# Strassen-Winograd form of the FFN down projection, with weight sums staged in DRAM during the mixer

A Trainium2 kernel in Tile, reviewed for correctness before it was run.

## The reference

~~~python
import jax, jax.numpy as jnp
from jax import lax
import numpy as np
D_MODEL = 1024
BATCH = 1
SEQ = 512
DEPTH = 1
N_BRANCH = 4
BRANCH_W = D_MODEL // N_BRANCH
N_GROUPS = 4
GROUP_W = BRANCH_W // N_GROUPS
SHORTCONV_K = 3
GLA_CHUNK = 64
GLA_RANK = 16
GLA_TAU = 16.0
SGU_CHUNK = 128
LRU_CONV_K = 4
LRU_C = 8.0
N_MEM = 256
XA_HEADS = 4
XA_HEAD_DIM = D_MODEL // XA_HEADS
D_FF = ((8 * D_MODEL // 3 + 127) // 128) * 128
FFN_CONV_K = 3
N_NORMS = 7
EPS = 1e-6
IN_WIDTHS = (BRANCH_W, BRANCH_W, BRANCH_W,
             BRANCH_W, BRANCH_W, BRANCH_W, BRANCH_W, GLA_RANK,
             BRANCH_W, BRANCH_W,
             BRANCH_W, BRANCH_W)
D_IN = sum(IN_WIDTHS)
SPLIT_POINTS = tuple(int(v) for v in np.cumsum(IN_WIDTHS)[:-1])
kernel_name = 'hybrid_gated_parallel_mixer_trunk'
def rms_norm(x, g):
    xf = x.astype(jnp.float32)
    y = xf * lax.rsqrt(jnp.mean(xf * xf, axis=-1, keepdims=True) + EPS)
    return (y * g.astype(jnp.float32)).astype(x.dtype)
def layer_norm(x, g, b):
    xf = x.astype(jnp.float32)
    mu = jnp.mean(xf, axis=-1, keepdims=True)
    var = jnp.mean(jnp.square(xf - mu), axis=-1, keepdims=True)
    y = (xf - mu) * lax.rsqrt(var + EPS) * g.astype(jnp.float32) + b.astype(jnp.float32)
    return y.astype(x.dtype)
def causal_dwconv(x, w, b=None):
    k = w.shape[0]
    y = lax.conv_general_dilated(
        x, w[:, None, :].astype(x.dtype), window_strides=(1,), padding=[(k - 1, 0)],
        dimension_numbers=('NWC', 'WIO', 'NWC'), feature_group_count=x.shape[-1])
    if b is not None:
        y = y + b.astype(x.dtype)
    return y
def shortconv_branch(bg, cg, xin, conv_w):
    return bg * causal_dwconv(cg * xin, conv_w)
def gla_branch(q, k, v, r, a_lr, w_alpha, b_alpha, norm_g):
    bsz, s, _ = q.shape
    n = s // GLA_CHUNK
    def heads(t):
        return t.astype(jnp.float32).reshape(bsz, n, GLA_CHUNK, N_GROUPS, GROUP_W)
    qh = heads(q) * (GROUP_W ** -0.5)
    kh, vh = heads(k), heads(v)
    glog = jax.nn.log_sigmoid((a_lr @ w_alpha + b_alpha).astype(jnp.float32)) / GLA_TAU
    gcum = jnp.cumsum(heads(glog), axis=2)
    g_last = gcum[:, :, -1]
    q_dec = qh * jnp.exp(gcum)
    k_dec = kh * jnp.exp(-gcum)
    causal = jnp.tril(jnp.ones((GLA_CHUNK, GLA_CHUNK), dtype=bool))
    scores = jnp.where(causal, jnp.einsum('bnihd,bnjhd->bnhij', q_dec, k_dec), 0.0)
    o_intra = jnp.einsum('bnhij,bnjhv->bnihv', scores, vh)
    k_to_end = kh * jnp.exp(g_last[:, :, None] - gcum)
    kv = jnp.einsum('bnjhd,bnjhv->bnhdv', k_to_end, vh)
    def step(state, inp):
        decay, kv_n = inp
        return jnp.exp(decay)[..., None] * state + kv_n, state
    init = jnp.zeros((bsz, N_GROUPS, GROUP_W, GROUP_W), jnp.float32)
    _, s_prev = lax.scan(step, init, (jnp.moveaxis(g_last, 1, 0), jnp.moveaxis(kv, 1, 0)))
    s_prev = jnp.moveaxis(s_prev, 0, 1)
    o = o_intra + jnp.einsum('bnihd,bnhdv->bnihv', q_dec, s_prev)
    o = o * lax.rsqrt(jnp.mean(o * o, axis=-1, keepdims=True) + EPS)
    o = o.reshape(bsz, s, BRANCH_W) * norm_g.astype(jnp.float32)
    return o.astype(q.dtype) * jax.nn.silu(r)
def sgu_branch(u, v, ln_g, ln_b, w_s, b_s):
    bsz, s, _ = v.shape
    n = s // SGU_CHUNK
    vn = layer_norm(v, ln_g, ln_b).reshape(bsz, n, SGU_CHUNK, N_GROUPS, GROUP_W)
    mask = jnp.tril(jnp.ones((SGU_CHUNK, SGU_CHUNK), dtype=w_s.dtype))
    mixed = jnp.einsum('gij,bnjgc->bnigc', w_s * mask, vn) + b_s.T[:, :, None]
    return u * mixed.reshape(bsz, s, BRANCH_W)
def rglru_branch(xr, gate, conv_w, conv_b, w_a, b_a, w_x, b_x, lam):
    bsz, s, _ = xr.shape
    xc = causal_dwconv(xr, conv_w, conv_b)
    xg = xc.reshape(bsz, s, N_GROUPS, GROUP_W)
    r = jax.nn.sigmoid(jnp.einsum('bsgi,gio->bsgo', xg, w_a).reshape(bsz, s, BRANCH_W) + b_a)
    i = jax.nn.sigmoid(jnp.einsum('bsgi,gio->bsgo', xg, w_x).reshape(bsz, s, BRANCH_W) + b_x)
    log_a = -LRU_C * r.astype(jnp.float32) * jax.nn.softplus(-lam.astype(jnp.float32))
    a = jnp.exp(log_a)
    mult = jnp.sqrt(-jnp.expm1(2.0 * log_a))
    bx = mult * (i * xc).astype(jnp.float32)
    def combine(lft, rgt):
        a1, b1 = lft
        a2, b2 = rgt
        return a1 * a2, a2 * b1 + b2
    _, h = lax.associative_scan(combine, (a, bx), axis=1)
    return h.astype(xr.dtype) * jax.nn.gelu(gate)
def hybrid_mixer(h, w_in, sc_conv_w, gla_w_alpha, gla_b_alpha, gla_norm_g,
                 sgu_ln_g, sgu_ln_b, sgu_w, sgu_b,
                 lru_conv_w, lru_conv_b, lru_w_a, lru_b_a, lru_w_x, lru_b_x, lru_lambda,
                 w_gate, b_gate, w_branch, w_mix_out):
    bsz, s, _ = h.shape
    proj = h @ w_in
    (a_b, a_c, a_x, q, k, v, r, a_lr, su, sv, rx, rg) = jnp.split(proj, SPLIT_POINTS, axis=-1)
    ya = shortconv_branch(a_b, a_c, a_x, sc_conv_w)
    yb = gla_branch(q, k, v, r, a_lr, gla_w_alpha, gla_b_alpha, gla_norm_g)
    yc = sgu_branch(su, sv, sgu_ln_g, sgu_ln_b, sgu_w, sgu_b)
    yd = rglru_branch(rx, rg, lru_conv_w, lru_conv_b, lru_w_a, lru_b_a, lru_w_x, lru_b_x, lru_lambda)
    y_stack = jnp.stack([ya, yb, yc, yd], axis=2)
    branch = jnp.einsum('bskc,kcd->bskd', y_stack, w_branch)
    gates = jax.nn.sigmoid((h @ w_gate).reshape(bsz, s, N_BRANCH, D_MODEL) + b_gate)
    merged = jnp.sum(gates * branch, axis=2)
    return merged @ w_mix_out
def cross_attention(h, mem_n, wq, wkv, wo):
    bsz, s, _ = h.shape
    m = mem_n.shape[1]
    q = (h @ wq).reshape(bsz, s, XA_HEADS, XA_HEAD_DIM)
    k, v = jnp.split(mem_n @ wkv, 2, axis=-1)
    k = k.reshape(bsz, m, XA_HEADS, XA_HEAD_DIM)
    v = v.reshape(bsz, m, XA_HEADS, XA_HEAD_DIM)
    sc = jnp.einsum('bshd,bmhd->bhsm', q, k).astype(jnp.float32) * (XA_HEAD_DIM ** -0.5)
    p = jax.nn.softmax(sc, axis=-1).astype(v.dtype)
    o = jnp.einsum('bhsm,bmhd->bshd', p, v).reshape(bsz, s, D_MODEL)
    return o @ wo
def conv_ffn(h, w_up, conv_w, conv_b, w_down):
    up = causal_dwconv(h @ w_up, conv_w, conv_b)
    g, val = jnp.split(up, 2, axis=-1)
    return (jax.nn.gelu(g) * val) @ w_down
def setup_inputs(seed: int = 0) -> dict:
    key = jax.random.key(seed)
    ks = iter(jax.random.split(key, 40))
    L, D, W, G, C = DEPTH, D_MODEL, BRANCH_W, N_GROUPS, GROUP_W
    def nrm(shape, scale):
        return jax.random.normal(next(ks), shape, jnp.float32) * scale
    def gain(shape):
        return 1.0 + nrm(shape, 0.05)
    a8 = jax.random.uniform(next(ks), (L, W), jnp.float32, 0.9, 0.999)
    a_base = a8 ** (1.0 / LRU_C)
    lru_lambda = jnp.log(a_base) - jnp.log1p(-a_base)
    return {
        'x': nrm((BATCH, SEQ, D), 1.0),
        'mem': nrm((BATCH, N_MEM, D), 1.0),
        'norm_g': gain((L, N_NORMS, D)),
        'w_in': nrm((L, D, D_IN), D ** -0.5),
        'sc_conv_w': nrm((L, SHORTCONV_K, W), SHORTCONV_K ** -0.5),
        'gla_w_alpha': nrm((L, GLA_RANK, W), GLA_RANK ** -0.5),
        'gla_b_alpha': nrm((L, W), 0.5),
        'gla_norm_g': gain((L, W)),
        'sgu_ln_g': gain((L, W)),
        'sgu_ln_b': nrm((L, W), 0.02),
        'sgu_w': nrm((L, G, SGU_CHUNK, SGU_CHUNK), SGU_CHUNK ** -0.5),
        'sgu_b': 1.0 + nrm((L, G, SGU_CHUNK), 0.1),
        'lru_conv_w': nrm((L, LRU_CONV_K, W), LRU_CONV_K ** -0.5),
        'lru_conv_b': nrm((L, W), 0.02),
        'lru_w_a': nrm((L, G, C, C), C ** -0.5),
        'lru_b_a': nrm((L, W), 0.1),
        'lru_w_x': nrm((L, G, C, C), C ** -0.5),
        'lru_b_x': nrm((L, W), 0.1),
        'lru_lambda': lru_lambda,
        'w_gate': nrm((L, D, N_BRANCH * D), D ** -0.5),
        'b_gate': nrm((L, N_BRANCH, D), 0.1),
        'w_branch': nrm((L, N_BRANCH, W, D), W ** -0.5),
        'w_mix_out': nrm((L, D, D), D ** -0.5),
        'xa_wq': nrm((L, D, D), D ** -0.5),
        'xa_wkv': nrm((L, D, 2 * D), D ** -0.5),
        'xa_wo': nrm((L, D, D), D ** -0.5),
        'ffn_w_up': nrm((L, D, 2 * D_FF), D ** -0.5),
        'ffn_conv_w': nrm((L, FFN_CONV_K, 2 * D_FF), FFN_CONV_K ** -0.5),
        'ffn_conv_b': nrm((L, 2 * D_FF), 0.02),
        'ffn_w_down': nrm((L, D_FF, D), D_FF ** -0.5),
    }
def reference(x, mem, norm_g, w_in, sc_conv_w, gla_w_alpha, gla_b_alpha, gla_norm_g,
              sgu_ln_g, sgu_ln_b, sgu_w, sgu_b,
              lru_conv_w, lru_conv_b, lru_w_a, lru_b_a, lru_w_x, lru_b_x, lru_lambda,
              w_gate, b_gate, w_branch, w_mix_out, xa_wq, xa_wkv, xa_wo,
              ffn_w_up, ffn_conv_w, ffn_conv_b, ffn_w_down):
    for l in range(DEPTH):
        g = norm_g[l]
        h = rms_norm(x, g[0])
        y = hybrid_mixer(h, w_in[l], sc_conv_w[l], gla_w_alpha[l], gla_b_alpha[l], gla_norm_g[l],
                         sgu_ln_g[l], sgu_ln_b[l], sgu_w[l], sgu_b[l],
                         lru_conv_w[l], lru_conv_b[l], lru_w_a[l], lru_b_a[l], lru_w_x[l], lru_b_x[l],
                         lru_lambda[l], w_gate[l], b_gate[l], w_branch[l], w_mix_out[l])
        x = x + rms_norm(y, g[1])
        h = rms_norm(x, g[2])
        mem_n = rms_norm(mem, g[4])
        y = cross_attention(h, mem_n, xa_wq[l], xa_wkv[l], xa_wo[l])
        x = x + rms_norm(y, g[3])
        h = rms_norm(x, g[5])
        y = conv_ffn(h, ffn_w_up[l], ffn_conv_w[l], ffn_conv_b[l], ffn_w_down[l])
        x = x + rms_norm(y, g[6])
    return x
_drawn_inputs = setup_inputs
def setup_inputs(seed=0):
    import zlib
    import numpy as np
    out = dict(_drawn_inputs(seed))
    spreads = {}
    factors = {'gla_norm_g': 4.345,
     'sgu_ln_g': 3.545,
     'sgu_ln_b': 8.0,
     'lru_b_a': 8.0,
     'lru_b_x': 8.0,
     'ffn_conv_b': 4.104}
    for name, (base, spread) in spreads.items():
        noise = np.random.default_rng([zlib.crc32(name.encode()), seed]).standard_normal(out[name].shape)
        drawn = base * np.exp(spread * noise) if base else spread * noise
        out[name] = __import__('jax').numpy.asarray(drawn.astype(out[name].dtype))
    for name, factor in factors.items():
        out[name] = (out[name] * factor).astype(out[name].dtype)
    return out
~~~

## The kernel before

This version passed the check below.

Parts that the change does not touch are left out, as marked.

~~~python
from contextlib import ExitStack, nullcontext
import concourse.bass as bass
import concourse.tile as tile
from concourse import mybir
from concourse.masks import make_identity
from concourse._compat import with_exitstack
F32 = mybir.dt.float32
F32R = mybir.dt.float32r
I32 = mybir.dt.int32
AF = mybir.ActivationFunctionType
ALU = mybir.AluOpType
AX = mybir.AxisListType
PSUM = bass.MemoryType.PSUM
P = 128
S = 512
D = 1024
KT = D // P
FF = 2816
NF = FF // P
NMEM = 256
EPS = 1e-6
NSLOT = 70
LOOK = 2
_PAR = {}
_off = 0
for _n, _w in (("norm", 7 * KT), ("scw", 6), ("balpha", 2), ("glang", 2), ("lcw", 8), ("lcb", 2),
               ("lba", 2), ("lbx", 2), ("bgate", 32), ("fcw", 3 * 2 * NF), ("fcb", 2 * NF)):
    _PAR[_n] = _off
    _off += _w
NPAR = _off
@with_exitstack
def tile_trunk(ctx: ExitStack, tc: tile.TileContext, a: dict, out: bass.AP):
    nc = tc.nc
    cp = ctx.enter_context(tc.tile_pool(name="cp", bufs=1))
    sp = ctx.enter_context(tc.tile_pool(name="sp", bufs=1))
    wp = ctx.enter_context(tc.tile_pool(name="wp", bufs=1))
    tp = ctx.enter_context(tc.tile_pool(name="tp", bufs=2))
    pp = ctx.enter_context(tc.tile_pool(name="pp", bufs=1, space=PSUM))
    scalar, vector, gpsimd, tensor, sync = nc.scalar, nc.vector, nc.gpsimd, nc.tensor, nc.sync
    free = list(range(NSLOT))
    held = {}
    serial = [0]
    def get(name, dt=F32):
        i = free.pop(0)
        serial[0] += 1
        t = sp.tile([P, S], dt, tag=f"s{i}", name=f"{name}_{serial[0]}")
        held[id(t)] = (i, t)
        return t
    def put(*ts):
        for t in ts:
            free.append(held.pop(id(t))[0])
    def bank(tag, name):
        serial[0] += 1
        return pp.tile([P, S], F32, tag=tag, bufs={"A": 2, "B": 4, "C": 2}[tag], name=f"{name}_{serial[0]}")
    def load_unit(ap, n):
        serial[0] += 1
        raw = wp.tile([P, 1024], F32, tag="raw", bufs=4, name=f"raw_{serial[0]}")
        hi = wp.tile([P, 1024], F32R, tag="whi", bufs=4, name=f"whi_{serial[0]}")
        lo = wp.tile([P, 1024], F32R, tag="wlo", bufs=4, name=f"wlo_{serial[0]}")
        sync.dma_start(raw[:, :n], ap)
        scalar.copy(hi[:, :n], raw[:, :n])
        vector.tensor_tensor(lo[:, :n], raw[:, :n], hi[:, :n].bitcast(F32), op=ALU.subtract)
        return lambda c0, c1: (hi[:, c0:c1], lo[:, c0:c1])
    js = (0, NF, 1, NF + 1)
    order = (2, 3, 0, 1)
    plan = [(a["w_in"][i], 1024) for i in range(18)]
    for kb in order:
        for m in range(KT):
            plan += [(a["w_br"][kb * 2 + m // 4], 1024)] if m % 4 == 0 else []
            plan += [(a["w_gate"][kb * KT + m], 1024)]
    for nm in ("w_mix", "w_k", "w_v", "w_q"):
        plan += [(a[nm][m], 1024) for m in range(KT)]
    plan += [(a["w_o"][m], 1024) for m in range(4)]
    plan += [(a["w_up"][j], 1024) for j in js[:3]]
    for f in range(2, NF):
        plan += [(a["w_up"][f], 1024), (a["w_up"][NF + f], 1024)]
    NP = NF // 2
    for c in (0, 1, 1):
        plan += [(a["w_down"][c * NP + i], 1024) for i in range(NP)]
    loaded, taken = [], [0]
    def prefetch(n):
        while len(loaded) < min(taken[0] + n, len(plan)):
            loaded.append(load_unit(*plan[len(loaded)]))
    def unit(ahead=LOOK):
        prefetch(1 + ahead)
        taken[0] += 1
        return loaded[taken[0] - 1]
    def unit_kept(ap, n=1024):
        serial[0] += 1
        raw = wp.tile([P, 1024], F32, tag="raw", bufs=4, name=f"raw_{serial[0]}")
        sync.dma_start(raw[:, :n], ap)
        ts = []
        for c in range(0, n, S):
            e = min(S, n - c)
            hi, lo = get("kwh", F32R), get("kwl", F32R)
            scalar.copy(hi[:, :e], raw[:, c:c + e])
            vector.tensor_tensor(lo[:, :e], raw[:, c:c + e], hi[:, :e].bitcast(F32), op=ALU.subtract)
            ts.append((hi, lo))
        def cols(c0, c1):
            hi, lo = ts[c0 // S]
            return hi[:, c0 % S:c0 % S + c1 - c0], lo[:, c0 % S:c0 % S + c1 - c0]
        return cols, [t for p in ts for t in p]
    def mm3(ps, w, x, first, last):
        tensor.matmul(ps, lhsT=w[0], rhs=x[0], start=first, stop=False)
        tensor.matmul(ps, lhsT=w[0], rhs=x[1], start=False, stop=False)
        tensor.matmul(ps, lhsT=w[1], rhs=x[0], start=False, stop=last)
    fibers = []
    def pump():
        if fibers:
            try:
                next(fibers[0])
            except StopIteration:
                fibers.pop(0)
    def drain():
        while fibers:
            pump()
    def dense(ps, wu, xs, width=P, base=0, first=True, last=True, tok=None):
        tok = slice(0, xs[0][0].shape[1]) if tok is None else tok
        n = len(xs)
        for k, (xh, xl) in enumerate(xs):
            c = base + k * width
            mm3(ps, wu(c, c + width), (xh[:, tok], xl[:, tok]), first and k == 0, last and k == n - 1)
            pump()
    def split(src, name, free_src=False):
        hi, lo = get(name + "h", F32R), get(name + "l", F32R)
        scalar.copy(hi, src)
        vector.tensor_tensor(lo, src, hi.bitcast(F32), op=ALU.subtract)
        if free_src:
            put(src)
        return hi, lo
    par = cp.tile([P, NPAR], F32, name="par")
    def pc(name, i):
        o = _PAR[name] + i
        return par[:, o:o + 1]
    def gcol(n, k):
        return pc("norm", n * KT + k)
    ident = cp.tile([P, P], F32, name="ident")
    make_identity(nc, ident)
    ones = cp.tile([P, 1], F32, name="ones")
    gpsimd.memset(ones, 1.0)
    epsc = cp.tile([P, 1], F32, name="epsc")
    gpsimd.memset(epsc, EPS)
    warm = tp.tile([P, 1], F32, tag="warm", bufs=1, name="warm")
    scalar.activation(warm, ones, AF.Sqrt)
    halfones = cp.tile([P, 2], F32, name="halfones")
    gpsimd.memset(halfones, 0.0)
    gpsimd.memset(halfones[0:64, 0:1], 1.0)
    gpsimd.memset(halfones[64:128, 1:2], 1.0)
    def rstd_tok(parts, name, red=None, width=D, t0=0, t1=4):
        red = ones if red is None else red
        w = red.shape[1]
        ps = bank("C", "sumtok")
        for t in range(t0, t1):
            for j, sq in enumerate(parts):
                tensor.matmul(ps[:, t * w:(t + 1) * w], lhsT=sq[:, t * P:(t + 1) * P], rhs=red,
                              start=j == 0, stop=j == len(parts) - 1)
        return rstd_of(ps, slice(t0 * w, t1 * w), name, width)
    def rstd_of(src, c, name, width=D):
        serial[0] += 1
        rs = tp.tile([P, 8], F32, tag="rs", bufs=4, name=f"{name}_{serial[0]}")
        scalar.activation(rs[:, c], src[:, c], AF.Sqrt, bias=epsc, scale=1.0 / width)
        vector.reciprocal(rs[:, c], rs[:, c])
        return rs
    class RowNorm:
        def __init__(self, src, n, name):
            self.src, self.n, self.name, self.todo = src, n, name, [(t, c) for t in range(n) for c in range(2)]
            self.parts = tp.tile([P, 2, 4], F32, tag="parts", bufs=2, name=f"{name}_parts")
        def step(self, count):
            for _ in range(count):
                t, c = self.todo.pop(0)
                row = get("row")
                sync.dma_start(row, self.src[t][:, c * S:(c + 1) * S])
                scalar.activation(row, row, AF.Square, accum_out=self.parts[:, c, t:t + 1])
                put(row)
        def rstd(self):
            self.step(len(self.todo))
            vector.tensor_add(self.parts[:, 0, 0:self.n], self.parts[:, 0, 0:self.n], self.parts[:, 1, 0:self.n])
            return rstd_of(self.parts[:, 0, :], slice(0, self.n), self.name)
    def bcast_tok(rs, w=1, t0=0, t1=4):
        ps = bank("C", "bctok")
        for t in range(t0, t1):
            for j in range(w):
                r = P // w
                tensor.matmul(ps[j * r:(j + 1) * r, t * P:(t + 1) * P],
                              lhsT=rs[:, t * w + j:t * w + j + 1].to_broadcast([P, r]), rhs=ident,
                              start=True, stop=True)
        return ps
    x = [get(f"x{k}") for k in range(KT)]
    VA = 256 + 16
    vps = [bank("B", f"va{t}") for t in range(4)]
    sps = [bank("A", f"sv{t}") for t in range(2)]
    gn0 = cp.tile([P, KT], F32, name="gn0")
    scalar.dma_start(gn0, a["par"][:, 0:KT])
    xg, svw = [], []
    xnorm = RowNorm(a["x_rows"], 4, "rs0")
    def rows(ps, k, wpair, tiles):
        for i, (xi, wi) in enumerate(((0, 0), (1, 0), (0, 1))):
            for bk, t in zip(ps, tiles):
                tensor.matmul(bk[:, 0:wpair[wi].shape[1]], lhsT=xg[k][xi][:, t * P:(t + 1) * P], rhs=wpair[wi],
                              start=k == 0 and i == 0, stop=k == KT - 1 and i == 2)
    for k in range(KT):
        sync.dma_start(x[k], a["xT"][k])
        raw = wp.tile([P, 1024], F32, tag="raw", bufs=4, name=f"rawv{k}")
        if k == 0:
            sync.dma_start(raw[:, 0:VA], a["w_vs"][k][:, 0:VA])
            sync.dma_start(raw[:, VA:VA + 256], a["w_vs"][k][:, VA:VA + 256])
        else:
            sync.dma_start(raw[:, 0:VA + 256], a["w_vs"][k])
        if k == 4:
# ... lines 210 to 212 left out
        wh = wp.tile([P, 1024], F32R, tag="whi", bufs=4, name=f"whv{k}")
        wl = wp.tile([P, 1024], F32R, tag="wlo", bufs=4, name=f"wlv{k}")
# ... lines 215 to 238 left out
    altok = tp.tile([P, 64], F32, tag="altok", bufs=1, name="altok")
# ... lines 240 to 283 left out
    walpha = cp.tile([16, 256], F32, name="walpha")
# ... lines 285 to 288 left out
    causal = cp.tile([P, P], F32, name="causal")
# ... lines 290 to 306 left out
    def sgu_fiber():
        vn = []
        for t in range(4):
# ... lines 310 to 314 left out
            st6 = tp.tile([P, 6], F32, tag="st6", name=f"st6_{t}")
            vector.bn_stats(st6, sv)
            mv = tp.tile([P, 2], F32, tag="mv", name=f"mv_{t}")
            vector.bn_aggr(mv, st6)
            sd = tp.tile([P, 1], F32, tag="sd", name=f"sd_{t}")
# ... lines 320 to 348 left out
    gl_dl = [tp.tile([P, 8], F32, tag="dl", name=f"dl{p}") for p in R2]
    gl_r = []
    def decay_fiber():
# ... lines 352 to 358 left out
        ee = wp.tile([P, 1024], F32, tag="raw", bufs=4, name="ee")
# ... lines 360 to 377 left out
    def gla_fiber(p):
# ... lines 379 to 439 left out
        for t in range(4):
            tensor.matmul(ps[:, 2 * t:2 * t + 2], lhsT=sq[:, t * P:(t + 1) * P], rhs=halfones, start=True, stop=True)
        rs = tp.tile([P, 8], F32, tag="rsg", name=f"rsg{p}")
        scalar.activation(rs, ps[:, 0:8], AF.Sqrt, bias=epsc, scale=1.0 / 64.0)
        vector.reciprocal(rs, rs)
        rw = get("rw")
# ... lines 446 to 449 left out
        for t in range(4):
            tt = slice(t * P, (t + 1) * P)
            tensor.matmul(rb[:, tt], lhsT=rw[:, tt], rhs=ident, start=True, stop=True)
        yield
        scalar.copy(sq, rb)
        vector.scalar_tensor_tensor(sq, o_ps, pc("glang", p), sq, op0=ALU.mult, op1=ALU.mult)
        put(*st, ktt, *ss, rw, gl_q[p], gl_k[p], gl_kte[p])
        while len(gl_r) <= p:
            yield
        vector.tensor_mul(sq, sq, gl_r[p])
        put(gl_r[p])
        y[1][p] = split(sq, "yb", True)
    lam = cp.tile([P, 2], F32, name="lam")
    la = [tp.tile([P, 2], F32, tag=f"la{i}", bufs=1, name=f"la{i}") for i in range(5)]
    pos8, neg8 = la[3], la[4]
    def lru_rate():
        sync.dma_start(lam, a["lam"])
        scalar.activation(la[0], lam, AF.Abs)
        scalar.activation(la[0], la[0], AF.Exp, scale=-1.0)
        vector.tensor_scalar(la[1], la[0], 2.0, None, op0=ALU.add)
        vector.reciprocal(la[1], la[1])
        vector.tensor_mul(la[0], la[0], la[1])
        vector.tensor_mul(la[1], la[0], la[0])
        vector.tensor_scalar(la[2], la[1], 1.0 / 17.0, 1.0 / 15.0, op0=ALU.mult, op1=ALU.add)
        for c in (13.0, 11.0, 9.0, 7.0, 5.0, 3.0, 1.0):
            vector.tensor_mul(la[2], la[2], la[1])
            vector.tensor_scalar(la[2], la[2], 1.0 / c, None, op0=ALU.add)
        vector.tensor_mul(la[2], la[2], la[0])
        vector.tensor_scalar(la[1], lam, -1.0, 0.0, op0=ALU.mult, op1=ALU.max)
        vector.scalar_tensor_tensor(la[1], la[2], 2.0, la[1], op0=ALU.mult, op1=ALU.add)
        vector.tensor_scalar(pos8, la[1], 8.0, None, op0=ALU.mult)
        vector.tensor_scalar(neg8, la[1], -8.0, None, op0=ALU.mult)
    def conv(dst, src, taps, wname, stride, off, bias):
        scalar.activation(dst, src, AF.Identity, bias=bias, scale=pc(wname, (taps - 1) * stride + off))
        for s in range(1, taps):
            vector.scalar_tensor_tensor(dst[:, s:S], src[:, 0:S - s], pc(wname, (taps - 1 - s) * stride + off),
                                        dst[:, s:S], op0=ALU.mult, op1=ALU.add)
    lru_h, lru_g = [None] * 2, []
    def lru_fiber(p, rx):
        xc = get("xc")
        conv(xc, rx, 4, "lcw", 2, p, pc("lcb", p))
        yield
        gr, gi = bank("C", "gr"), bank("C", "gi")
        for i, ps in enumerate((gr, gi)):
            for t in R2:
                tt = slice(t * 256, (t + 1) * 256)
                tensor.matmul(ps[:, tt], lhsT=lruw[:, i * 256 + p * P:i * 256 + (p + 1) * P], rhs=xc[:, tt],
                              start=True, stop=True)
        yield
        rr, ii = rx, get("ii")
        scalar.activation(rr, gr, AF.Sigmoid, bias=pc("lba", p))
        scalar.activation(ii, gi, AF.Sigmoid, bias=pc("lbx", p))
        vector.tensor_mul(xc, xc, ii)
        av = get("av")
        scalar.activation(av, rr, AF.Exp, scale=neg8[:, p:p + 1])
        scalar.activation(rr, rr, AF.Tanh, scale=pos8[:, p:p + 1])
        vector.tensor_mul(ii, av, av)
        vector.scalar_tensor_tensor(ii, ii, 1.0, rr, op0=ALU.add, op1=ALU.mult)
        scalar.activation(ii, ii, AF.Sqrt)
        vector.tensor_mul(xc, xc, ii)
        vector.tensor_tensor_scan(rr, av, xc, 0.0, op0=ALU.mult, op1=ALU.add)
        put(xc, ii, av)
        while len(lru_g) <= p:
# ... lines 513 to 515 left out
        put(rr)
        y[3][p] = split(gg, "yd", True)
    fibers += [decay_fiber(), sgu_fiber()]
    for p in R2:
        kr = normed(w_in("AB"[p]), "kr")
        vector.tensor_mul(gl_kte[p], kr, gl_kte[p])
        vector.tensor_mul(gl_k[p], kr, gl_k[p])
        put(kr)
    drain()
    lru_rate()
    for p in R2:
        ps = w_in("B")
        vector.scalar_tensor_tensor(gl_q[p], ps, 0.125, gl_q[p], op0=ALU.mult, op1=ALU.mult)
    for p in R2:
        rx = normed(w_in(), "rx")
        fibers.append(lru_fiber(p, rx))
        if p == 0:
            fibers.append(gla_fiber(0))
    fibers.append(gla_fiber(1))
    for p in R2:
        ps = w_in()
        vector.tensor_tensor(mixed[p], ps, mixed[p], op=ALU.mult)
        y[2][p] = split(mixed[p], "yc", True)
    for p in R2:
        gg = normed(w_in(), "gg")
        scalar.activation(gg, gg, AF.Gelu_apprx_tanh)
        lru_g.append(gg)
    sc = [normed(w_in(), "ac") for _ in R2]
    for p in R2:
        vector.tensor_mul(sc[p], sc[p], rb0s)
        ps = w_in()
        vector.tensor_tensor(sc[p], ps, sc[p], op=ALU.mult)
        cv = get("cv")
        conv(cv, sc[p], 3, "scw", 2, p, 0.0)
        vector.tensor_mul(cv, cv, rb0s)
        put(sc[p])
        sc[p] = cv
    for p in R2:
        ps = w_in()
        vector.tensor_tensor(sc[p], ps, sc[p], op=ALU.mult)
        y[0][p] = split(sc[p], "ya", True)
    for p in R2:
        r = normed(w_in(), "r")
        sg = get("sg")
        scalar.activation(sg, r, AF.Sigmoid)
        vector.tensor_mul(sg, sg, r)
        put(r)
        gl_r.append(sg)
    acc = [None] * KT
    merged = []
    for ki, kb in enumerate(order):
        for m in range(KT):
            if m % 4 == 0:
                wb = unit()
            wg = unit()
            gp = bank("A", "gate")
            dense(gp, wg, xg)
            if kb == 1:
                drain()
            bp = bank("C", "br")
            dense(bp, wb, y[kb], base=(m % 4) * 256)
            sg = normed(gp, "sg")
            scalar.activation(sg, sg, AF.Sigmoid, bias=pc("bgate", kb * KT + m))
            vector.tensor_tensor(sg, bp, sg, op=ALU.mult)
            if ki == 0:
                acc[m] = sg
            else:
                vector.tensor_add(acc[m], acc[m], sg)
                put(sg)
                if ki == 3:
                    merged.append(split(acc[m], "mg", True))
        for p in range(2):
            put(*y[kb][p])
    for t in xg:
        put(*t)
    put(rb0s, lruw, *vt)
    mm = [get("mem") for _ in range(4)]
    for j in range(4):
        sync.dma_start(mm[j], a["memT"][j])
    rsm = RowNorm(a["mem_rows"], 2, "rsm").rstd()
    rbm = bcast_tok(rsm, t1=2)
    mem = []
    for j in range(4):
        for i in range(2):
            c = slice(i * 256, (i + 1) * 256)
            vector.scalar_tensor_tensor(mm[j][:, c], mm[j][:, c], gcol(4, 2 * j + i), rbm[:, 0:256],
                                        op0=ALU.mult, op1=ALU.mult)
        mem.append(split(mm[j], "mem", True))
    memk = [(mem[k // 2][0][:, (k % 2) * 256:(k % 2 + 1) * 256],
             mem[k // 2][1][:, (k % 2) * 256:(k % 2 + 1) * 256]) for k in range(KT)]
    LO, HI = slice(0, 256), slice(256, S)
    HALF = (slice(0, S), slice(S, D))
    T4 = range(4)
    def gains(n):
        g2 = [get("gain") for _ in range(2)]
        for c in range(2):
            sync.dma_start(g2[c], a["g_rows"][n, HALF[c]].partition_broadcast(P))
        return g2
    class TokNorm:
        def __init__(self, name):
            self.ss = tp.tile([P, 8], F32, tag="tss", bufs=6, name=f"ss_{name}")
            self.rs = tp.tile([P, 4], F32, tag="trs", bufs=6, name=f"rs_{name}")
        def square(self, src, t, c):
            sq = get("sq")
            scalar.activation(sq, src, AF.Square, accum_out=self.ss[:, c * 4 + t:c * 4 + t + 1])
            put(sq)
        def add(self, t0, t1):
            vector.tensor_add(self.rs[:, t0:t1], self.ss[:, t0:t1], self.ss[:, 4 + t0:4 + t1])
        def root(self, t0, t1):
            r = self.rs[:, t0:t1]
            scalar.activation(r, r, AF.Sqrt, bias=epsc, scale=1.0 / D)
            vector.reciprocal(r, r)
        def col(self, t):
            return self.rs[:, t:t + 1]
    def tok_unit(ps, xs, ts, kp, wu):
        n = len(xs)
        for t in ts:
            tt = slice(t * P, (t + 1) * P)
            for i in range(2):
                k = 2 * kp + i
                mm3(ps[t], (xs[k][0][:, tt], xs[k][1][:, tt]), wu(i * S, (i + 1) * S), k == 0, k == n - 1)
    xt = [[get("xt") for _ in range(2)] for _ in T4]
    for t in T4:
        for c in range(2):
            sync.dma_start(xt[t][c], a["x_rows"][t][:, HALF[c]])
    g1 = gains(1)
    n1, n2 = TokNorm("n1"), TokNorm("n2")
    yt = [[None, None] for _ in T4]
    for c in range(2):
        ps = [bank("B" if c == 0 else "AACC"[t], "mo") for t in T4]
        for kp in range(4):
            tok_unit(ps, merged, T4, kp, unit())
        for t in T4:
            n1.square(ps[t], t, c)
            yt[t][c] = get("yt")
            vector.tensor_tensor(yt[t][c], ps[t], g1[c], op=ALU.mult)
            if t == 0:
                scalar.activation(warm, n1.ss[:, c * 4:c * 4 + 1], AF.Sqrt, scale=0.0, bias=epsc)
    for t in merged:
        put(*t)
    put(*g1)
    n1.add(0, 4)
    n1.root(0, 4)
    for c in range(2):
        for t in T4:
            vector.scalar_tensor_tensor(xt[t][c], yt[t][c], n1.col(t), xt[t][c], op0=ALU.mult, op1=ALU.add)
            put(yt[t][c])
            n2.square(xt[t][c], t, c)
    n2.add(0, 4)
    n2.root(0, 4)
    qs = cp.tile([P, 8], F32, name="qs")
    vector.tensor_scalar(qs[:, 0:4], n2.rs, 1.0 / 16.0, None, op0=ALU.mult)
    vector.tensor_scalar(qs[:, 4:8], n2.rs, -1.0 / 16.0, None, op0=ALU.mult)
    h2 = []
    def turn2(ks, tags):
        pss = []
        for k, tag in zip(ks, tags):
            ps = bank(tag, "h2T")
            for t in T4:
                tensor.transpose(ps[:, t * P:(t + 1) * P], xt[t][k // 4][:, (k % 4) * P:(k % 4 + 1) * P], ident)
            pss.append(ps)
        for k, ps in zip(ks, pss):
            hi, lo = get("h2h", F32R), get("h2l", F32R)
            scalar.activation(hi, ps, AF.Copy, scale=gcol(2, k))
            vector.scalar_tensor_tensor(lo, ps, gcol(2, k), hi.bitcast(F32), op0=ALU.mult, op1=ALU.subtract)
            h2.append((hi, lo))
    kk = [(get("kh", F32R), get("kl", F32R)) for _ in range(4)]
    for m in range(KT):
        ps = bank("A", "kT")
        dense(ps[:, 0:256], unit(), memk)
        c = slice((m % 2) * 256, (m % 2 + 1) * 256)
        hi, lo = kk[m // 2]
        scalar.copy(hi[:, c], ps[:, 0:256])
        vector.tensor_tensor(lo[:, c], ps[:, 0:256], hi[:, c].bitcast(F32), op=ALU.subtract)
        if m == 6:
            turn2(range(4), "BBBB")
    vv = [[None] * 2 for _ in range(2)]
    for cb in range(2):
        ps = [bank("B", "v") for _ in range(2)]
        for kp in range(4):
            wu = unit()
            for t in range(2):
                for i in range(2):
# ... lines 699 to 706 left out
    for t in mem:
        put(*t)
    def wq(hd):
        q = []
        for i in range(2):
# ... lines 712 to 717 left out
    def scores(hd, q):
        serial[0] += 1
        pr = tp.tile([P, 1024], F32, tag="pr", bufs=3, name=f"p_{serial[0]}")
        mx = tp.tile([P, 8], F32, tag="mx", bufs=4, name=f"mx_{serial[0]}")
# ... lines 722 to 737 left out
        vector.reciprocal(mx[:, 4:8], mx[:, 4:8])
        p3 = pr.rearrange("p (t m) -> p t m", t=4)
        vector.tensor_tensor(p3, p3, mx[:, 4:8].unsqueeze(2).to_broadcast([P, 4, 256]), op=ALU.mult)
        for d in range(2):
            put(*q[d])
        return pr
    def pv(hd, pr):
        pt = []
        banks = [bank("B", "pT") for _ in range(2)]
        for mt, ps in enumerate(banks):
            for t in range(4):
                tensor.transpose(ps[:, t * P:(t + 1) * P], pr[:, t * 256 + mt * P:t * 256 + (mt + 1) * P], ident)
        for ps in banks:
            pt.append(split(ps, "pt"))
        o = []
        for d in range(2):
            ps = bank("B", "oT")
            c0 = (hd % 2) * 256 + d * P
            for mt in range(2):
                vh, vl = vv[mt][hd // 2]
                mm3(ps, (vh[:, c0:c0 + P], vl[:, c0:c0 + P]), pt[mt], mt == 0, mt == 1)
            o.append(split(ps, "o"))
        for t in pt:
            put(*t)
        return o
    o = []
    qh, ph = {0: wq(0)}, {}
    def attend(hd):
        ph[hd] = scores(hd, qh.pop(hd))
        put(*kk[hd])
    for hd in range(4):
        if hd < 3:
            qh[hd + 1] = wq(hd + 1)
            if hd == 2:
                for t in h2:
                    put(*t)
        if hd < 2:
            attend(hd)
            if hd == 1:
                o += pv(0, ph.pop(0))
        elif hd == 2:
            attend(2)
            o += pv(1, ph.pop(1))
            attend(3)
    o += pv(2, ph.pop(2))
    o += pv(3, ph.pop(3))
    for t in range(2):
        for cb in range(2):
            put(*vv[t][cb])
    g3 = gains(3)
    n3, n4 = TokNorm("n3"), TokNorm("n4")
    ps = [bank("AACC"[t], "wo") for t in T4]
    for kp in range(4):
        tok_unit(ps, o, T4, kp, unit())
    kept = [unit_kept(a["w_o"][4 + kp]) for kp in range(4)]
    upw = [unit(0) for _ in js[:3]]
    upk = unit_kept(a["w_up"][js[3]])
    upw.append(upk[0])
    def wo_post(ps, t, c):
        n3.square(ps, t, c)
        if c == 1:
            n3.add(t, t + 1)
        yt[t][c] = get("yt")
        vector.tensor_tensor(yt[t][c], ps, g3[c], op=ALU.mult)
    for t in T4:
        wo_post(ps[t], t, 0)
        if t == 0:
            scalar.activation(warm, n3.ss[:, 0:1], AF.Sqrt, scale=0.0, bias=epsc)
    h3 = [(get("h3h", F32R), get("h3l", F32R)) for _ in range(KT)]
    hn = [[None, None] for _ in T4]
    def wo_tile(t, ps, kps):
        for kp in kps:
            tok_unit({t: ps}, o, (t,), kp, kept[kp][0])
    def residual2(t, ps):
        with tc.high_priority() if t != 2 else nullcontext():
            wo_post(ps, t, 1)
            n3.root(t, t + 1)
            for c in range(2):
                vector.scalar_tensor_tensor(xt[t][c], yt[t][c], n3.col(t), xt[t][c], op0=ALU.mult, op1=ALU.add)
                put(yt[t][c])
                n4.square(xt[t][c], t, c)
            n4.add(t, t + 1)
            n4.root(t, t + 1)
            for c in range(2):
                hn[t][c] = get("hn")
                scalar.activation(hn[t][c], xt[t][c], AF.Copy, scale=n4.col(t))
    def turn3(t0):
        tok = slice(t0 * P, (t0 + 2) * P)
        for kp in range(4):
            ps = bank("AACC"[kp], "h3T")
            for i in range(2):
                k = 2 * kp + i
                for t in (t0, t0 + 1):
                    tensor.transpose(ps[:, i * 256 + (t - t0) * P:i * 256 + (t - t0 + 1) * P],
                                     hn[t][k // 4][:, (k % 4) * P:(k % 4 + 1) * P], ident)
            with tc.high_priority():
                for i in range(2):
                    k = 2 * kp + i
                    src = ps[:, i * 256:(i + 1) * 256]
                    hi, lo = h3[k]
                    scalar.activation(hi[:, tok], src, AF.Copy, scale=gcol(5, k))
                    vector.scalar_tensor_tensor(lo[:, tok], src, gcol(5, k), hi[:, tok].bitcast(F32),
                                                op0=ALU.mult, op1=ALU.subtract)
        put(*hn[t0], *hn[t0 + 1])
    for t in T4:
        ps = bank("B", "wo")
        wo_tile(t, ps, range(4) if t < 3 else range(2))
        if t == 3:
            turn3(0)
            wo_tile(t, ps, (2, 3))
        residual2(t, ps)
    put(*g3)
    for t in o:
        put(*t)
    for c, ts in kept:
        put(*ts)
    def up_post(j, ps):
        c = get("c")
        conv(c, ps, 3, "fcw", 2 * NF, j, pc("fcb", j))
        return c
    def up(j):
        ps = bank("A", "up")
        dense(ps, unit(), h3)
        return up_post(j, ps)
    def gate_up(cg, cv):
        scalar.activation(cg, cg, AF.Gelu_apprx_tanh)
        vector.tensor_mul(cg, cg, cv)
        put(cv)
        return split(cg, "g", True)
    ups = [bank("B", "up") for _ in js]
    for tok in (LO, HI):
        for k in range(KT):
            if tok == LO and k == KT - 2:
                turn3(2)
            for i in range(4):
                mm3(ups[i][:, tok], upw[i](k * P, (k + 1) * P), (h3[k][0][:, tok], h3[k][1][:, tok]),
                    k == 0, k == KT - 1)
    put(*upk[1])
    prefetch(3)
    g = [None] * NF
    for f in range(2, NF):
        cg = up(f)
        cv = up(NF + f)
        g[f] = gate_up(cg, cv)
        if f in (3, 5):
            i = f - 3
            cg, cv = up_post(js[i], ups[i]), up_post(js[i + 1], ups[i + 1])
            g[f // 2 - 1] = gate_up(cg, cv)
    for t in h3:
        put(*t)
    g6 = gains(6)
    n5 = TokNorm("n5")
    def down_post(ps, t, c):
        n5.square(ps, t, c)
        if c == 1:
            n5.add(t, t + 1)
        yt[t][c] = get("yt")
        vector.tensor_tensor(yt[t][c], ps, g6[c], op=ALU.mult)
    def finish(t):
        n5.root(t, t + 1)
        for c in range(2):
            vector.scalar_tensor_tensor(yt[t][c], yt[t][c], n5.col(t), xt[t][c], op0=ALU.mult, op1=ALU.add)
            sync.dma_start(out[t][:, HALF[c]], yt[t][c])
        put(*yt[t])
    ps = [bank("B", "dn") for _ in range(4)]
    for fp in range(NP):
        tok_unit(ps, g, T4, fp, unit())
    for t in range(4):
        down_post(ps[t], t, 0)
        if t == 0:
            scalar.activation(warm, n5.ss[:, 0:1], AF.Sqrt, scale=0.0, bias=epsc)
    for ts, tag in (((0, 1), "A"), ((2, 3), "C")):
        ps = {t: bank(tag, "dn") for t in ts}
        wus = []
        for fp in range(NP):
            wus.append(unit(3 if fp < NP - 2 else 2))
            if fp < NP - 2:
                tok_unit(ps, g, ts, fp, wus[-1])
        for t in ts:
            for fp in (NP - 2, NP - 1):
                tok_unit(ps, g, (t,), fp, wus[fp])
            down_post(ps[t], t, 1)
            finish(t)
def _layout(inp):
    import numpy as np
    i = {k: np.asarray(v) for k, v in inp.items()}
    def mt(w, width=P):
        k, m = w.shape
        return np.ascontiguousarray(
            w.reshape(k // P, P, m // width, width).transpose(2, 1, 0, 3).reshape(m // width, P, (k // P) * width))
    def cols(v):
        v = v.reshape(-1, v.shape[-1])
        return v.reshape(v.shape[0], -1, P).transpose(2, 0, 1).reshape(P, -1)
    d = {}
    d["xT"] = np.ascontiguousarray(i["x"][0].T).reshape(KT, P, S)
    d["memT"] = np.ascontiguousarray(
        i["mem"][0].T.reshape(4, 2, P, NMEM).transpose(0, 2, 1, 3)).reshape(4, P, 2 * NMEM)
    w = i["w_in"][0]
    names = ("ab", "ac", "ax", "q", "k", "v", "r", "alr", "su", "sv", "rx", "rg")
    widths = (256,) * 7 + (16,) + (256,) * 4
    seg, o = {}, 0
    for n, wd in zip(names, widths):
        seg[n] = w[:, o:o + wd]
        o += wd
    d["w_in"] = mt(np.concatenate([seg[n] for n in ("k", "q", "rx", "su", "rg", "ac", "ax", "ab", "r")], axis=1))
    d["x_rows"] = i["x"][0].reshape(4, P, D)
    d["mem_rows"] = i["mem"][0].reshape(2, P, D)
    def moving(w):
        k, m = w.shape
        return np.ascontiguousarray(
            w.reshape(k // 256, 2, P, m // S, S).transpose(3, 0, 2, 1, 4).reshape(-1, P, 2 * S))
    d["w_vs"] = np.concatenate([seg["v"], seg["alr"], seg["sv"]], axis=1).reshape(KT, P, 528)
    d["par"] = np.ascontiguousarray(np.concatenate([
        cols(i["norm_g"][0]), cols(i["sc_conv_w"][0]), cols(i["gla_b_alpha"]), cols(i["gla_norm_g"]),
        cols(i["lru_conv_w"][0]), cols(i["lru_conv_b"]), cols(i["lru_b_a"]), cols(i["lru_b_x"]),
        cols(i["b_gate"][0]), cols(i["ffn_conv_w"][0]), cols(i["ffn_conv_b"])], axis=1))
    d["lam"] = np.ascontiguousarray(cols(i["lru_lambda"]))
    d["ln_g"] = i["sgu_ln_g"][0]
    d["ln_b"] = i["sgu_ln_b"][0]
    d["sgu_wT"] = np.ascontiguousarray(i["sgu_w"][0].transpose(2, 0, 1)).reshape(P, S)
    d["sgu_b"] = i["sgu_b"][0]
    d["lru_w_a"] = i["lru_w_a"][0]
    d["lru_w_x"] = i["lru_w_x"][0]
    d["w_alpha"] = i["gla_w_alpha"][0]
    d["w_gate"] = mt(i["w_gate"][0])
    d["w_br"] = np.ascontiguousarray(
        i["w_branch"][0].reshape(4, 2, P, 2, 4, P).transpose(0, 3, 2, 4, 1, 5)).reshape(8, P, 1024)
    d["w_mix"] = moving(i["w_mix_out"][0])
# ... lines 966 to 969 left out
    d["w_up"] = mt(i["ffn_w_up"][0])
    d["w_down"] = moving(i["ffn_w_down"][0])
    d["g_rows"] = i["norm_g"][0]
    return {k: np.ascontiguousarray(v) for k, v in d.items()}
def kernel(**inputs):
    import numpy as _np
# ... lines 976 to 981 left out
    for name, v in _layout(inputs).items():
        arrays[f"in_{name}"] = v
        args[name] = nc.dram_tensor(f"in_{name}", v.shape, _mybir.dt.from_np(v.dtype), kind="ExternalInput").ap()
    out = nc.dram_tensor("out_y", (S // P, P, D), F32, kind="ExternalOutput").ap()
    with _tile.TileContext(nc) as tc:
        tile_trunk(tc, args, out)
    r = _run(nc, [arrays], core_ids=[0])
    return _np.ascontiguousarray(_np.asarray(r.results[0]["out_y"]).reshape(1, S, D))
~~~

## The change

The down projection is recast as a two-by-two block product over token halves, paired K blocks and output halves, so that seven block products replace eight. The sums of `w_down` quarters are formed during the gate and branch loop, on DMA and VectorE time that is otherwise spare, and are parked in a DRAM tile `wsum` that the normal weight prefetch reads later. Three of the sums of activation blocks are formed in place in `pair_up` and the fourth in `second_a`, and they are split into high and low parts in `second_a` and `second_b`. The last two K pairs of each pass are held back so that PSUM evacuation overlaps the remaining matmuls.

~~~diff
--- before.py
+++ after.py
@@ -35,8 +35,9 @@
     sp = ctx.enter_context(tc.tile_pool(name="sp", bufs=1))
     wp = ctx.enter_context(tc.tile_pool(name="wp", bufs=1))
     tp = ctx.enter_context(tc.tile_pool(name="tp", bufs=2))
     pp = ctx.enter_context(tc.tile_pool(name="pp", bufs=1, space=PSUM))
+    dp = ctx.enter_context(tc.tile_pool(name="dp", bufs=1, space=bass.MemoryType.DRAM))
     scalar, vector, gpsimd, tensor, sync = nc.scalar, nc.vector, nc.gpsimd, nc.tensor, nc.sync
     free = list(range(NSLOT))
     held = {}
     serial = [0]
@@ -74,10 +75,13 @@
     plan += [(a["w_up"][j], 1024) for j in js[:3]]
     for f in range(2, NF):
         plan += [(a["w_up"][f], 1024), (a["w_up"][NF + f], 1024)]
     NP = NF // 2
-    for c in (0, 1, 1):
-        plan += [(a["w_down"][c * NP + i], 1024) for i in range(NP)]
+    wsum = dp.tile([2 * NP, P, 1024], F32, name="wsum")
+    for i in range(NP):
+        plan += [(a["w_down"][i], 1024), (wsum[i], 1024)]
+    for i in range(NP):
+        plan += [(wsum[NP + i], 1024), (a["w_down"][NP + i][:, S:2 * S], S)]
     loaded, taken = [], [0]
     def prefetch(n):
         while len(loaded) < min(taken[0] + n, len(plan)):
             loaded.append(load_unit(*plan[len(loaded)]))
@@ -560,15 +564,38 @@
         scalar.activation(sg, r, AF.Sigmoid)
         vector.tensor_mul(sg, sg, r)
         put(r)
         gl_r.append(sg)
+    quarters = {}
+    def sums_load(i):
+        q = [[get("wq") for _ in R2] for _ in R2]
+        for r in R2:
+            for c in R2:
+                gpsimd.dma_start(q[r][c], a["w_down"][c * NP + i][:, r * S:(r + 1) * S])
+        quarters[i] = q
+    def sums(i):
+        (b11, b12), (b21, b22) = quarters.pop(i)
+        vector.tensor_add(b11, b11, b12)
+        vector.tensor_add(b12, b12, b22)
+        vector.tensor_add(b22, b22, b11)
+        vector.tensor_add(b21, b21, b22)
+        gpsimd.dma_start(wsum[i][:, 0:S], b11)
+        gpsimd.dma_start(wsum[i][:, S:2 * S], b22)
+        gpsimd.dma_start(wsum[NP + i][:, 0:S], b21)
+        gpsimd.dma_start(wsum[NP + i][:, S:2 * S], b12)
+        put(b11, b12, b21, b22)
     acc = [None] * KT
     merged = []
     for ki, kb in enumerate(order):
         for m in range(KT):
             if m % 4 == 0:
                 wb = unit()
             wg = unit()
+            step = ki * KT + m - 2
+            if step >= 0 and step % 3 == 0 and step // 3 < NP:
+                sums_load(step // 3)
+            if step >= 2 and (step - 2) % 3 == 0 and (step - 2) // 3 < NP:
+                sums((step - 2) // 3)
             gp = bank("A", "gate")
             dense(gp, wg, xg)
             if kb == 1:
                 drain()
@@ -862,9 +889,22 @@
     def gate_up(cg, cv):
         scalar.activation(cg, cg, AF.Gelu_apprx_tanh)
         vector.tensor_mul(cg, cg, cv)
         put(cv)
-        return split(cg, "g", True)
+        return cg
+    gp1 = [None] * NP
+    def pair_up(i):
+        g0, g1 = g[2 * i], g[2 * i + 1]
+        hi, lo = get("gh", F32R), get("gl", F32R)
+        for j, t in enumerate((g0, g1)):
+            c = slice(j * 256, (j + 1) * 256)
+            scalar.copy(hi[:, c], t[:, LO])
+            vector.tensor_tensor(lo[:, c], t[:, LO], hi[:, c].bitcast(F32), op=ALU.subtract)
+        vector.tensor_sub(g1[:, LO], g0[:, LO], g1[:, LO])
+        vector.tensor_sub(g0[:, LO], g0[:, LO], g0[:, HI])
+        vector.tensor_sub(g0[:, HI], g1[:, HI], g0[:, HI])
+        vector.tensor_add(g1[:, LO], g1[:, LO], g0[:, HI])
+        gp1[i] = (hi, lo)
     ups = [bank("B", "up") for _ in js]
     for tok in (LO, HI):
         for k in range(KT):
             if tok == LO and k == KT - 2:
@@ -882,43 +922,124 @@
         if f in (3, 5):
             i = f - 3
             cg, cv = up_post(js[i], ups[i]), up_post(js[i + 1], ups[i + 1])
             g[f // 2 - 1] = gate_up(cg, cv)
+            if f == 5:
+                pair_up(0)
+        if f % 2 == 1:
+            pair_up(f // 2)
     for t in h3:
         put(*t)
     g6 = gains(6)
     n5 = TokNorm("n5")
-    def down_post(ps, t, c):
-        n5.square(ps, t, c)
-        if c == 1:
+    def down_post(t, c):
+        n5.square(yt[t][c], t, c)
+        if c == (1 if t < 2 else 0):
             n5.add(t, t + 1)
-        yt[t][c] = get("yt")
-        vector.tensor_tensor(yt[t][c], ps, g6[c], op=ALU.mult)
+        vector.tensor_tensor(yt[t][c], yt[t][c], g6[c], op=ALU.mult)
     def finish(t):
         n5.root(t, t + 1)
         for c in range(2):
             vector.scalar_tensor_tensor(yt[t][c], yt[t][c], n5.col(t), xt[t][c], op0=ALU.mult, op1=ALU.add)
             sync.dma_start(out[t][:, HALF[c]], yt[t][c])
         put(*yt[t])
-    ps = [bank("B", "dn") for _ in range(4)]
-    for fp in range(NP):
-        tok_unit(ps, g, T4, fp, unit())
-    for t in range(4):
-        down_post(ps[t], t, 0)
-        if t == 0:
-            scalar.activation(warm, n5.ss[:, 0:1], AF.Sqrt, scale=0.0, bias=epsc)
-    for ts, tag in (((0, 1), "A"), ((2, 3), "C")):
-        ps = {t: bank(tag, "dn") for t in ts}
-        wus = []
-        for fp in range(NP):
-            wus.append(unit(3 if fp < NP - 2 else 2))
-            if fp < NP - 2:
-                tok_unit(ps, g, ts, fp, wus[-1])
+    def product(ps, x, off, w, first, last, ts=(0, 1)):
         for t in ts:
-            for fp in (NP - 2, NP - 1):
-                tok_unit(ps, g, (t,), fp, wus[fp])
-            down_post(ps[t], t, 1)
-            finish(t)
+            tt = slice(off + t * P, off + (t + 1) * P)
+            mm3(ps[t], (x[0][:, tt], x[1][:, tt]), w, first, last)
+    T2 = (0, 1)
+    ops = {}
+    def second_a(i):
+        g0, g1 = g[2 * i], g[2 * i + 1]
+        r = get("r2")
+        hi, lo = get("sh", F32R), get("sl", F32R)
+        vector.tensor_add(r[:, HI], g0[:, LO], g1[:, HI])
+        scalar.copy(hi[:, LO], g0[:, HI])
+        scalar.copy(hi[:, HI], r[:, HI])
+        vector.tensor_sub(lo[:, LO], g0[:, HI], hi[:, LO].bitcast(F32))
+        vector.tensor_sub(lo[:, HI], r[:, HI], hi[:, HI].bitcast(F32))
+        put(r)
+        ops[i] = (hi, lo)
+    p1, p2, p6, p5 = ([bank(tag, "dn") for _ in T2] for tag in "BBCA")
+    second_a(0)
+    held_a = []
+    for i in range(NP):
+        wa, ws = unit(), unit()
+        if i + 1 < NP:
+            second_a(i + 1)
+        f, l = i == 0, i == NP - 1
+        todo = [(p1, gp1[i], 0, wa(0, S), f, l), (p2, gp1[i], 256, wa(S, 2 * S), f, l),
+                (p6, ops[i], 256, ws(S, 2 * S), f, l), (p5, ops[i], 0, ws(0, S), f, l)]
+        if i < NP - 2:
+            for p in todo:
+                product(*p)
+            put(*gp1[i], *ops.pop(i))
+        else:
+            held_a.append(todo)
+    d0, d1 = [get("d0") for _ in T2], [get("d1") for _ in T2]
+    for n in range(4):
+        for t in T2:
+            for todo in held_a:
+                product(*todo[n], ts=(t,))
+        for t in T2:
+            if n == 0:
+                yt[t][0] = get("yt")
+                scalar.copy(yt[t][0], p1[t])
+            elif n == 2:
+                vector.tensor_sub(d0[t], p6[t], yt[t][0])
+                vector.tensor_add(yt[t][0], yt[t][0], p2[t])
+                down_post(t, 0)
+                if t == 0:
+                    scalar.activation(warm, n5.ss[:, 0:1], AF.Sqrt, scale=0.0, bias=epsc)
+            else:
+                vector.tensor_sub(d1[t], d0[t], p5[t])
+    for i in (NP - 2, NP - 1):
+        put(*gp1[i], *ops.pop(i))
+    def second_b(i):
+        g0, g1 = g[2 * i], g[2 * i + 1]
+        ah, al = get("sh", F32R), get("sl", F32R)
+        bh, bl = get("sh", F32R), get("sl", F32R)
+        scalar.copy(ah, g1)
+        vector.tensor_sub(al, g1, ah.bitcast(F32))
+        scalar.copy(bh[:, LO], g0[:, LO])
+        vector.tensor_sub(bl[:, LO], g0[:, LO], bh[:, LO].bitcast(F32))
+        put(g0, g1)
+        ops[i] = (ah, al), (bh, bl)
+    p3, p7, p4 = ([bank(tag, "dn") for _ in T2] for tag in "BBC")
+    second_b(0)
+    held_b = []
+    for i in range(NP):
+        wz, wb = unit(), unit()
+        if i + 1 < NP:
+            second_b(i + 1)
+        f, l = i == 0, i == NP - 1
+        ga, gb = ops[i]
+        todo = [(p3, ga, 0, wb(0, S), f, l), (p7, gb, 0, wz(S, 2 * S), f, l), (p4, ga, 256, wz(0, S), f, l)]
+        if i < NP - 2:
+            for p in todo:
+                product(*p)
+            put(*ga, *gb)
+        else:
+            held_b.append(todo)
+    for n in range(3):
+        for t in T2:
+            for todo in held_b:
+                product(*todo[n], ts=(t,))
+            if n == 0:
+                yt[t][1] = get("yt")
+                vector.tensor_sub(yt[t][1], d1[t], p3[t])
+                down_post(t, 1)
+                finish(t)
+            elif n == 1:
+                yt[t + 2][1] = d1[t]
+                vector.tensor_sub(d1[t], d1[t], p7[t])
+                vector.scalar_tensor_tensor(d0[t], d0[t], -1.0, p7[t], op0=ALU.mult, op1=ALU.add)
+                down_post(t + 2, 1)
+            else:
+                yt[t + 2][0] = d0[t]
+                vector.tensor_add(d0[t], d0[t], p4[t])
+                down_post(t + 2, 0)
+                finish(t + 2)
 def _layout(inp):
     import numpy as np
     i = {k: np.asarray(v) for k, v in inp.items()}
     def mt(w, width=P):
~~~

## The check

The check is the build for the chip, then a run in the instruction-level simulator with its race detector on. The run must end, and the outputs must be finite and agree with the reference within bounds. The ways it can end:

A. it passes
B. a data race: two accesses to the same memory (SBUF, PSUM or DRAM) that nothing orders, a PSUM bank conflict among them
C. a semaphore race: a wait that different increments can meet, or an increment or clear that is not ordered with a wait and can change what the wait sees
D. deadlock or hang: instructions wait on each other for ever, whether the build finds the cycle, the simulator stops, or the run times out
E. NaN or inf turns up in an output or on the way
F. wrong values: finite, but they differ from the reference by more than the check allows
G. a read of memory that was never written or still holds another tile's data, or an access out of bounds
H. the build refuses the kernel: no space, an operand or instruction that the hardware rules do not allow, or a check of the builder such as low-precision accumulation
I. the chip stops the program with an error

## The review, before the run

**Algebra: safe.** After `pair_up`, g0 holds A11−A21 and A22−A21, and g1 holds A11−A12−A21+A22 and A22. `sums` yields B11+B12, B11+B12+B22, B12+B22 and the sum of all four quarters.
- P1+P2 gives C11.
- P6−P1−P5−P3 reduces to A11·B12+A12·B22, which is C12.
- d1−P7 gives C22.
- −d0+P7+P4 gives C21.

The quarter indexing `a["w_down"][c * NP + i][:, r * S:(r + 1) * S]` matches `moving`.

**`wsum` coverage: broken.** `NF` is 22, so `NP` is 11 and pairs 0..10 are needed.
- The mixer loop makes 4×8 = 32 trips, so `step = ki * KT + m - 2` runs from −2 to 29.
- `sums_load(step // 3)` fires at steps 0, 3, ..., 27, which is i = 0..9. Pair 10 needs step 30.
- `sums((step - 2) // 3)` fires at steps 2, 5, ..., 29, again i = 0..9. Pair 10 needs step 32.
- No later code finishes the job, so `wsum[10]` and `wsum[21]` are never written.
- The plan still loads both through `(wsum[i], 1024)` and `(wsum[NP + i], 1024)`. They feed P5, P6, P7 and P4 at i = 10. The simulator's fill for such DRAM is NaN.

**First evacuation loop: broken.** `for n in range(4)` tests `n == 0`, then `elif n == 2`, then `else`.
- The `else` is meant for n = 3, but n = 1 takes it too.
- `vector.tensor_sub(d1[t], d0[t], p5[t])` therefore runs at n = 1. `d0` has only come from `get("d0")`; its first write is `vector.tensor_sub(d0[t], p6[t], yt[t][0])` at n = 2.
- A tile gets its slot at its first write, so this read reaches a tile with no data. The bytes of a recycled `s{i}` slot belong to an earlier tile.
- P5 is also only a partial sum there, because its last two pairs run at n = 3. The Trainium skill's page "PSUM — Partial Sum Buffer" says that hardware allows a synchronised read inside a group.
- The n = 3 pass overwrites `d1` with the right value. The stray read is dead arithmetic, but it is still a read of unwritten memory.

**Slots in `sp`: safe where visible.**
- Only one quarter set of 4 is live at a time in the mixer. An estimate gives about 60 of 70 there, though some fiber lines are not shown.
- At `pair_up(10)` the count is 22 g + 22 gp1 + 16 h3 + 8 xt = 68.
- After h3 is freed, the first pass peaks near 59.

**Weight buffers: safe.** At i = 10 units 18..21 are held in the four `whi`/`wlo` slots while units 22 and 23 are already requested. Those two wait for the held products. The products do not depend on them, and other ready work can pass the waiting copies. In the second pass the last four units fill the four slots exactly, and the plan is exhausted.

**PSUM: safe.** p1 and p2 fill B, p6 fills C and p5 fills A, which is 8 banks. p3, p7 and p4 reuse B and C after evacuation, and first writes follow tag order. Each [128, 512] F32 product fills one bank with a single accumulation group.

**Ordering through DRAM: safe.** `wsum` is a pool tile, so Tile orders the gpsimd stores before the sync loads for the pairs that are written. All `sums` calls precede the first `wsum` load in trace order.

**Norm bookkeeping: safe.** `n5.add` fires on the second column of each token tile in either order. `finish(t + 2)` releases `d0` and `d1` as `yt[t + 2]`.

**Numerics: safe apart from the above.** The 3-term split is kept, and Winograd sums lose only a little fp32 accuracy.

The places that deserve the least trust are the step schedule that feeds `wsum` and the bare `else` over n. Both read memory that was never written. The NaN fill leaves some chance that the first report is a non-finite value, and a builder check could stop it earlier still.

A 2%, B 2%, C 1%, D 5%, E 17%, F 3%, G 61%, H 8%, I 1%.

Forecast: G

## The result

The version produced NaN or inf.

~~~text
NonfiniteError: wsum_72 has 131072 nan elements, 100%
~~~

## The repair

A later version passed the same check. Against the failing version:

~~~diff
--- before.py
+++ after.py
@@ -584,23 +584,23 @@
         gpsimd.dma_start(wsum[NP + i][:, S:2 * S], b12)
         put(b11, b12, b21, b22)
     acc = [None] * KT
     merged = []
     for ki, kb in enumerate(order):
         for m in range(KT):
             if m % 4 == 0:
                 wb = unit()
             wg = unit()
-            step = ki * KT + m - 2
-            if step >= 0 and step % 3 == 0 and step // 3 < NP:
+            step = ki * KT + m - 5
+            if step >= 0 and step % 3 == 0:
                 sums_load(step // 3)
-            if step >= 2 and (step - 2) % 3 == 0 and (step - 2) // 3 < NP:
-                sums((step - 2) // 3)
+            if step >= 2 and step % 3 == 2:
+                sums(step // 3)
             gp = bank("A", "gate")
             dense(gp, wg, xg)
             if kb == 1:
                 drain()
             bp = bank("C", "br")
             dense(bp, wb, y[kb], base=(m % 4) * 256)
             sg = normed(gp, "sg")
             scalar.activation(sg, sg, AF.Sigmoid, bias=pc("bgate", kb * KT + m))
             vector.tensor_tensor(sg, bp, sg, op=ALU.mult)
@@ -704,18 +704,22 @@
         for k, ps in zip(ks, pss):
             hi, lo = get("h2h", F32R), get("h2l", F32R)
             scalar.activation(hi, ps, AF.Copy, scale=gcol(2, k))
             vector.scalar_tensor_tensor(lo, ps, gcol(2, k), hi.bitcast(F32), op0=ALU.mult, op1=ALU.subtract)
             h2.append((hi, lo))
     kk = [(get("kh", F32R), get("kl", F32R)) for _ in range(4)]
     for m in range(KT):
         ps = bank("A", "kT")
         dense(ps[:, 0:256], unit(), memk)
+        if m in (2, 4):
+            sums(8 + m // 2)
+        if m in (0, 2):
+            sums_load(9 + m // 2)
         c = slice((m % 2) * 256, (m % 2 + 1) * 256)
         hi, lo = kk[m // 2]
         scalar.copy(hi[:, c], ps[:, 0:256])
         vector.tensor_tensor(lo[:, c], ps[:, 0:256], hi[:, c].bitcast(F32), op=ALU.subtract)
         if m == 6:
             turn2(range(4), "BBBB")
     vv = [[None] * 2 for _ in range(2)]
     for cb in range(2):
         ps = [bank("B", "v") for _ in range(2)]
@@ -984,19 +988,19 @@
             if n == 0:
                 yt[t][0] = get("yt")
                 scalar.copy(yt[t][0], p1[t])
             elif n == 2:
                 vector.tensor_sub(d0[t], p6[t], yt[t][0])
                 vector.tensor_add(yt[t][0], yt[t][0], p2[t])
                 down_post(t, 0)
                 if t == 0:
                     scalar.activation(warm, n5.ss[:, 0:1], AF.Sqrt, scale=0.0, bias=epsc)
-            else:
+            elif n == 3:
                 vector.tensor_sub(d1[t], d0[t], p5[t])
     for i in (NP - 2, NP - 1):
         put(*gp1[i], *ops.pop(i))
     def second_b(i):
         g0, g1 = g[2 * i], g[2 * i + 1]
         ah, al = get("sh", F32R), get("sl", F32R)
         bh, bl = get("sh", F32R), get("sl", F32R)
         scalar.copy(ah, g1)
         vector.tensor_sub(al, g1, ah.bitcast(F32))
~~~

## Which parts matter

Each of these was run through the same check:

- only the part of the repair at lines 593 to 597 (from `step = ki * KT + m - 2`) of the failing version: produced NaN or inf, as before
- only the part of the repair at lines 713 to 713 (from `c = slice((m % 2) * 256, (m % 2 + 1) * 256)`) of the failing version: read memory that it had not written, or went out of bounds ("RuntimeError: Attempt to read data for sbuf tensor d0_926_7342 (id: 1082) accessed memory that's potentially conflicting with /   - gh_761_5804 (line 47, id: 851)")
- only the part of the repair at lines 993 to 993 (from `else:`) of the failing version: produced NaN or inf, as before
- the repair without its part at lines 593 to 597 (from `step = ki * KT + m - 2`) of the failing version: passed the check
- the repair without its part at lines 713 to 713 (from `c = slice((m % 2) * 256, (m % 2 + 1) * 256)`) of the failing version: produced NaN or inf, as before
- the repair without its part at lines 993 to 993 (from `else:`) of the failing version: read memory that it had not written, or went out of bounds ("RuntimeError: Attempt to read data for sbuf tensor d0_922_7326 (id: 1078) accessed memory that's potentially conflicting with /   - gh_757_5788 (line 47, id: 847)")

## Why

**The fault.** The pipeline that fills `wsum` is cut short. `NF` is 22, so `NP` is 11, and the plan loads `(wsum[i], 1024)` and `(wsum[NP + i], 1024)` for i = 0..10.

The mixer loop makes 4×8 = 32 trips, so `step = ki * KT + m - 2` runs from −2 to 29.
- `sums_load(step // 3)` fires at steps 0, 3, ..., 27, which is i = 0..9.
- `sums((step - 2) // 3)` fires at steps 2, 5, ..., 29, which is again i = 0..9.
- Pair 10 would need steps 30 and 32. The guard `< NP` looks like the limit, but the loop ends before it acts.

So `wsum[10]` and `wsum[21]` are never stored.

**How the message arises.** In the first down-projection pass each trip takes two units. Unit index j, counted from the first down unit, requests up to j + 2. `wsum[10]` is index 21, so it is requested at j = 19, the second `unit()` of trip i = 9. `load_unit` then copies a slab that still holds the NaN fill. One slab is 128 × 1024 = 131072 elements, which is the message's count and explains its "100%". The whole tile is 22 times that size. The message gives no index, but `wsum[10]` precedes `wsum[21]` in the plan.

**A second fault behind it.** In `for n in range(4)` the bare `else:` catches n = 1 as well as n = 3. At n = 1, `vector.tensor_sub(d1[t], d0[t], p5[t])` reads `d0`, whose first write is at n = 2. That code comes after the `wsum[10]` request, so the first fault hid it. With only the part at line 713 applied, the run gets past `wsum` and stops at "Attempt to read data for sbuf tensor d0_926_7342", against bytes still marked as a `gh` tile.

**The repair.**
- Line 713 is the cure for the NaN. In the K loop, `sums_load(9 + m // 2)` at m = 0 and 2 loads pairs 9 and 10. `sums(8 + m // 2)` at m = 2 and 4 forms and stores them. Without this part the NaN returns.
- Line 993, `elif n == 3:`, cures the early read of `d0`. Without it the run reads `d0` too soon. Alone, it leaves the NaN.
- Lines 593 to 597 are not needed. With −5 the steps run from −5 to 26, so the mixer covers only i = 0..8, and alone this still gives NaN. It hands pair 9 to the K loop. The repair without it passed, with pair 9 formed twice and the same sums stored again.

The tile serials agree with that double work. The run with only line 713 names `d0_926` and `gh_761`. The run without line 993 names `d0_922` and `gh_757`. Each differs by four, which is one extra set of four `get("wq")` tiles.

Lines 713 and 993 together are therefore a sufficient repair, as run. A version whose K loop handles only pair 10 on top of the old schedule should also do (not run).

**Not settled.** No run shows why the schedule was moved by three trips, or what `d1` held after the stray subtraction.

## On a chip

Yes for `wsum`: by the code, P5, P6, P7 and P4 would use whatever DRAM held in place of pair 10's sums. The per-token norm over both column halves would then spread the error to the whole output; no page says what unwritten DRAM holds. By the code, the early read of `d0` would leave the output unharmed, since n = 3 overwrites `d1`; neither was run on a chip.

## The review in hindsight

The review named both faults with the right arithmetic, including that pair 10 needs steps 30 and 32 and that `wsum[10]` and `wsum[21]` stay unwritten. It chose G and gave E 17%; the result is E.

The step that went wrong is "The NaN fill leaves some chance that the first report is a non-finite value". The review had already written "The simulator's fill for such DRAM is NaN", but it lumped the two reads together as "memory that was never written" and did not work out which came first or how each would be reported.

The code answers both. `wsum` is the only tile taken from the DRAM pool `dp`, so no earlier tile of that pool owned its bytes, and reading it meets the NaN fill. `d0` sits in a recycled `s{i}` slot, where the read is refused. The `wsum[10]` load is requested in trip i = 9 of the first pass, before the loop over n that touches `d0`. That order points to E first, with G waiting behind it, as the run with only line 713 showed.

## What to carry to other kernels

When work is spread over the trips of another loop, compute the last index that the schedule reaches and compare it with the last index that is read; a guard such as `< NP` does not show that the loop runs that far. When a bare `else` ends a chain over a trip number, list every value that falls into it. When two unwritten reads are found, order them in the code and ask what each memory holds: here the fresh DRAM tile gave NaN, while the recycled SBUF slot gave a refused read.
